# A change to a kernel

A Trainium2 kernel in raw Bass. Each change is traced through the code before it is run; then its result is given, and at the end why.

## The inputs

From the reference program:

~~~python
D_MODEL = 1024
BATCH = 1
SEQ = 512
DEPTH = 2
DEC_BATCH = 8
DEC_SEQ = 8
PAST_LEN = 4096
PAGE_SIZE = 128
N_META = 16
D_MIX = D_MODEL
D_A = D_MIX // 2
D_R = D_MIX - D_A
H_A = 4
DK = D_A // H_A
DV = D_A // H_A
CHUNK = 64
CONV_W = 4
NB_R = 8
BW_R = D_R // NB_R
C_RG = 8.0
D_FF = ((8 * D_MODEL // 3 + 127) // 128) * 128
D_IN = 4 * D_A + 2 * H_A + 2 * D_R
EPS = 1e-6
kernel_name = "hymba_deltanet_rglru_macaron_step"
_drawn_inputs = setup_inputs
def setup_inputs(seed: int = 0) -> dict:
    key = jax.random.key(seed)
    ks = iter(jax.random.split(key, 48))
    f32 = jnp.float32
    def nrm(shape, scale):
        return jax.random.normal(next(ks), shape, f32) * scale
    def gain(shape):
        return 1.0 + nrm(shape, 0.02)
    a_log = jnp.log(jax.random.uniform(next(ks), (DEPTH, H_A), f32, 1.0, 16.0))
    dtv = jnp.exp(jax.random.uniform(next(ks), (DEPTH, H_A), f32, math.log(1e-3), math.log(1e-1)))
    dt_bias = dtv + jnp.log(-jnp.expm1(-dtv))
    a_c = jax.random.uniform(next(ks), (DEPTH, D_R), f32, 0.9, 0.999)
    a_base = a_c ** (1.0 / C_RG)
    lru_lambda = jnp.log(a_base) - jnp.log1p(-a_base)
    return {
        'x_prompt': nrm((BATCH, SEQ, D_MODEL), 1.0),
        'x_sample': nrm((DEC_BATCH, DEC_SEQ, D_MODEL), 1.0),
        'state_delta': nrm((DEPTH, DEC_BATCH, H_A, DK, DV), 0.1),
        'state_delta_conv': nrm((DEPTH, DEC_BATCH, CONV_W - 1, 3 * D_A), 1.0),
        'state_lru': nrm((DEPTH, DEC_BATCH, D_R), 0.5),
        'state_lru_conv': nrm((DEPTH, DEC_BATCH, CONV_W - 1, D_R), 1.0),
        'meta_tokens': nrm((N_META, D_MODEL), 1.0),
        'norm_ffn1': gain((DEPTH, D_MODEL)),
        'w_ffn1_gate': nrm((DEPTH, D_MODEL, D_FF), D_MODEL ** -0.5),
        'w_ffn1_up': nrm((DEPTH, D_MODEL, D_FF), D_MODEL ** -0.5),
        'w_ffn1_down': nrm((DEPTH, D_FF, D_MODEL), D_FF ** -0.5),
        'norm_mix': gain((DEPTH, D_MODEL)),
        'w_in': nrm((DEPTH, D_MODEL, D_IN), D_MODEL ** -0.5),
        'conv_qkv': nrm((DEPTH, CONV_W, 3 * D_A), CONV_W ** -0.5),
        'a_log': a_log,
        'dt_bias': dt_bias,
        'norm_delta_out': gain((DEPTH, DV)),
        'conv_lru_w': nrm((DEPTH, CONV_W, D_R), CONV_W ** -0.5),
        'conv_lru_b': nrm((DEPTH, D_R), 0.01),
        'w_rgate': nrm((DEPTH, NB_R, BW_R, BW_R), BW_R ** -0.5),
        'b_rgate': nrm((DEPTH, D_R), 0.01),
        'w_igate': nrm((DEPTH, NB_R, BW_R, BW_R), BW_R ** -0.5),
        'b_igate': nrm((DEPTH, D_R), 0.01),
        'lru_lambda': lru_lambda,
        'w_out': nrm((DEPTH, D_MIX, D_MODEL), D_MIX ** -0.5),
        'norm_ffn2': gain((DEPTH, D_MODEL)),
        'w_ffn2_gate': nrm((DEPTH, D_MODEL, D_FF), D_MODEL ** -0.5),
        'w_ffn2_up': nrm((DEPTH, D_MODEL, D_FF), D_MODEL ** -0.5),
        'w_ffn2_down': nrm((DEPTH, D_FF, D_MODEL), D_FF ** -0.5),
        'norm_final': gain((D_MODEL,)),
    }
def setup_inputs(seed=0):
    import zlib
    import numpy as np
    out = dict(_drawn_inputs(seed))
    spreads = {}
    factors = {'norm_ffn1': 3.668,
     'norm_delta_out': 20.856,
     'b_rgate': 24.457,
     'b_igate': 8.0,
     'norm_ffn2': 5.239,
     'norm_final': 8.561}
    for name, (base, spread) in spreads.items():
        noise = np.random.default_rng([zlib.crc32(name.encode()), seed]).standard_normal(out[name].shape)
        drawn = base * np.exp(spread * noise) if base else spread * noise
        out[name] = __import__('jax').numpy.asarray(drawn.astype(out[name].dtype))
    for name, factor in factors.items():
        out[name] = (out[name] * factor).astype(out[name].dtype)
    return out
~~~

## The kernel

This version passes the check below. Parts that the changes do not touch are left out, as marked.

~~~python
from contextlib import ExitStack
import numpy as np
import concourse.bass as bass
from concourse import mybir
F32 = mybir.dt.float32
F32R = mybir.dt.float32r
ACT = mybir.ActivationFunctionType
ALU = mybir.AluOpType
P = 128
DEPTH, D, SEQ, N_META = 2, 1024, 512, 16
SEQS, SLEN = 8, 8
TP = N_META + SEQ
TS = SEQS * SLEN
# ... lines 14 to 18 left out
H, DK, DR = 4, 128, 512
# ... lines 20 to 25 left out
CH = [TS, P, P, P, P, TP - 4 * P]
T0 = [TP, 0, P, 2 * P, 3 * P, 4 * P]
NCH = len(CH)
LEVELS = [[2, 4]] + [[2, 4, 8, 16, 32, 64]] * 4 + [[2, 4, 8]]
# ... lines 30 to 34 left out
M_TRI, M_TRIS, M_GT, M_GTS, M_L1T, M_L2, M_L4, M_L8, M_L16, M_L32, M_L64, M_ID, M_ONE = range(13)
N_MASKS, IND = 13, slice(96, 104)
# ... lines 37 to 52 left out
def chunk_masks():
# ... lines 54 to 62 left out
    for s, at in LEVEL_MASK.items():
        m[at] = (row // (2 * s) == col // (2 * s)) & (row % (2 * s) >= s) & (col % (2 * s) < s)
    m[M_L1T] = (row // 2 == col // 2) & (col % 2 == 1) & (row % 2 == 0)
    m[M_ID] = row == col
# ... lines 67 to 69 left out
def build(nc, I, O):
# ... lines 71 to 75 left out
    with ctx:
# ... lines 77 to 79 left out
        with ExitStack() as st:
            y1, attn1, kdec1, vn1, r_s, v_new, o_s, qs = (
                sb(n, [P, H, P], F32, st) for n in ("y1", "attn1", "kdec1", "vn1", "r_s", "v_new", "o_s", "qs"))
            p_c, z_c = (sb(n, [P, H * P // 2], F32, st) for n in ("p_c", "z_c"))
# ... lines 84 to 96 left out
        mask = sb("mask", [P, N_MASKS, P])
# ... lines 98 to 117 left out
        with ExitStack() as st:
# ... lines 119 to 122 left out
            em, attn0, nt, z_m, y0 = (sb(n, [P, H, P], F32, st) for n in ("em", "attn0", "nt", "z_m", "y0"))
# ... lines 124 to 137 left out
        y_c, attn, kdec, vn_s = (y0, y1), (attn0, attn1), (kdec0, kdec1), (vn0, vn1)
        s0b = lt[:, :, :].rearrange("p a t -> p (a t)")[:, 0:2048].rearrange("p (h s d) -> p h s d", h=2, s=SEQS)
        vseg = cp[:, :, :].rearrange("p a t -> p (a t)")[:, 0:SEGS * P].rearrange("p (s d) -> p s d", s=SEGS)
        ks_t = acc[:, 0:4 * TS].rearrange("p (b k t) -> p b k t", b=2, k=2)
        pair = [ctx.enter_context(nc.psum_tensor(f"pair{n}", [P, 2, 512], F32)) for n in "ABCD"]
        PA0, PA1, PB0, PB1, PC0, PC1, PD0, PD1 = (pair[i // 2][:, i % 2, :] for i in range(8))
        w_loaded = [sem("w_loaded0"), sem("w_loaded1")]
        w_hi_done, w_lo_done, unit_done = (sem(n) for n in (
            "w_hi_done", "w_lo_done", "unit_done"))
        silu_done, prod_done, mid_hi_done, mid_done = (sem(n) for n in (
            "silu_done", "prod_done", "mid_hi_done", "mid_done"))
        h_hi_done, h_done, sq_hi_done, sq_done, ss_used = (sem(n) for n in (
            "h_hi_done", "h_done", "sq_hi_done", "sq_done", "ss_used"))
        rms_done, rstd_done, init_done = (sem(n) for n in (
            "rms_done", "rstd_done", "init_done"))
        x_loaded, gain_loaded, mask_loaded, small_loaded, s0a_loaded, s0b_loaded = (sem(n) for n in (
            "x_loaded", "gain_loaded", "mask_loaded", "small_loaded", "s0a_loaded", "s0b_loaded"))
        states_out, y_out, y_stored = (sem(n) for n in (
            "states_out", "y_out", "y_stored"))
        pad_done, conv_step, conv_done, kqv_done = (sem(n) for n in (
            "pad_done", "conv_step", "conv_done", "kqv_done"))
        wba_hi_done, wba_done, lg_done, lg_scaled, logit_done, kq_sq_done, kq_sum_done = (sem(n) for n in (
            "wba_hi_done", "wba_done", "lg_done", "lg_scaled", "logit_done", "kq_sq_done", "kq_sum_done"))
        tok_d, tok_a, gsum_done, gexp_done = (sem(n) for n in (
            "tok_d", "tok_a", "gsum_done", "gexp_done"))
        gelu_done, ri_done, lru_a, lru_d, silu_z_done = (sem(n) for n in (
            "gelu_done", "ri_done", "lru_a", "lru_d", "silu_z_done"))
        grhs_done, dt_done, em_done, emm_done, kq_done = (sem(n) for n in (
            "grhs_done", "dt_done", "em_done", "emm_done", "kq_done"))
        kt_done, vt_done, kdec_done, vscaled_done, nt_done, attn_done = (sem(n) for n in (
            "kt_done", "vt_done", "kdec_done", "vscaled_done", "nt_done", "attn_done"))
        y0_tmp, y0_done, z0_done, z_init, nz_done, p_done, zp_done, z_upd, zt_done, y_upd = (sem(n) for n in (
            "y0_tmp", "y0_done", "z0_done", "z_init", "nz_done", "p_done", "zp_done", "z_upd", "zt_done", "y_upd"))
        ks_done, qs_done, qs_scaled, r_done, zr_done, vnew_done, av_done, kv_done, s_done = (sem(n) for n in (
            "ks_done", "qs_done", "qs_scaled", "r_done", "zr_done", "vnew_done", "av_done", "kv_done", "s_done"))
        o_done, o_sq_done, o_step, o_rms_done, on_done, ot_done, og_done = (sem(n) for n in (
            "o_done", "o_sq_done", "o_step", "o_rms_done", "on_done", "ot_done", "og_done"))
        seg_done, kst_done, kstt_done, vseg_done, segkv_done, seg_s_done = (sem(n) for n in (
            "seg_done", "kst_done", "kstt_done", "vseg_done", "segkv_done", "seg_s_done"))
        oy_hi_done, oy_done = (sem(n) for n in (
            "oy_hi_done", "oy_done"))
        taken = [sem("taken" + n) for n in "ABCD"]
        block = ctx.enter_context(nc.Block())
# ... lines 181 to 186 stand in the diff
            return ap.unsqueeze(1).to_broadcast([ap.shape[0], n, ap.shape[1]])
        def cols(pr):
            return pair[pr][:, :, 0:HALF]
        def tiles(ap):
            return ap.rearrange("p (a t) -> p a t", a=2)
        def seq(ap, n=SEQS):
            return ap.rearrange("p (b t) -> p b t", b=n)
        def samples(buf, first, n):
            return seq(buf[:, SAMP0:PAD])[:, :, first:first + n]
        def xc(c):
            return s0a[:, :, :, :].rearrange("p h s d -> p (h s d)")[:, (c % 3) * T:(c % 3 + 1) * T]
        def head(t, n, m):
            return t[0:n, :, 0:m]
        def bank(b, n, m):
            return b[0:n, 0:H * m].rearrange("p (h m) -> p h m", h=H)
        def lower(ap, s):
            return ap.rearrange("p h (b t) -> p h b t", t=2 * s)[:, :, :, 0:s]
        def packed(b, n, s):
            return b[0:n, 0:H * n // 2].rearrange("p (h b t) -> p h b t", h=H, t=s)
        def tok_e(c, n, after):
            if c == 0:
                return e_gs[0:n, after * H:(after + 1) * H]
            if c == NCH - 1:
                return e_gt[0:n, after * H:(after + 1) * H]
            return e_g[0:n, after * 16 + (c - 1) * H:after * 16 + c * H]
        def seg_state(h, s):
            return (s0a if h < 2 else s0b)[:, h % 2, s, :]
        PARTS = ((P, slice(1, 5)), (CH[0], slice(0, 1)), (CH[5], slice(5, 6)))
        @block.sync
        def _(eng):
            for k in range(KT):
                eng.dma_start(x[:, k, :], I["xT"][k]).then_inc(x_loaded, 16)
            eng.sem_inc(w_lo_done, 2)
            def load(u, pairs, src, at, n):
                with eng.Fori(0, pairs) as it:
                    for s in range(2):
                        eng.wait_ge(w_lo_done, u + it * 2 + (s + 1))
                        eng.dma_start(w_raw[:, s, 0:n], src[at + it * 2 + s]).then_inc(w_loaded[s], 16)
            def ffn(l, f):
                u = l * U_LAYER + B_FFN[f]
                load(u, FA, I["wgu"], l * (4 * FT) + f * 2 * FT, KT * P)
                load(u + 2 * FA, KT // 2, I["wda"], l * (2 * KT) + f * KT, FA * P)
                load(u + (2 * FA + KT), FB, I["wgu"], l * (4 * FT) + (f * 2 * FT + 2 * FA), KT * P)
                load(u + (2 * FT + KT), KT // 2, I["wdb"], l * (2 * KT) + f * KT, FB * P)
            with eng.Fori(0, DEPTH) as l:
                ffn(l, 0)
                load(l * U_LAYER + B_MIX, U_MIX // 2, I["win"], l * U_MIX, KT * P)
                load(l * U_LAYER + B_OUT, U_OUT // 2, I["wout"], l * U_OUT, KT * P)
                ffn(l, 1)
            for k in range(KT):
                eng.wait_ge(y_out, k + 1)
                eng.dma_start(O["y"][k], x[:, k, :]).then_inc(y_stored, 16)
            eng.wait_ge(y_stored, 16 * KT)
            eng.wait_ge(states_out, DEPTH * 16 * 5)
        @block.gpsimd
        def _(eng):
            count = eng.alloc_register("awaited_count")
            def apart(sem, value):
                eng.reg_mov(count, value)
                eng.wait_ge(mask_loaded, 16)
                eng.wait_ge(sem, count)
            eng.dma_start(gain0[:, :], I["gain0"]).then_inc(gain_loaded, 16)
            eng.dma_start(mask[:, :, :], I["mask"]).then_inc(mask_loaded, 16)
            with eng.Fori(0, DEPTH) as l:
                eng.wait_ge(rstd_done, l * NORMS + 1)
                for dst, name in ((vec[:, :], "vec"), (w_ba[:, :], "wba"), (w_ri[:, :, :, :], "wri"),
                                  (conv_hist[:, :, :, :], "chist"), (lru_h0[:, :, :], "lru0")):
                    eng.dma_start(dst, I[name][l]).then_inc(small_loaded, 16)
                u = l * U_LAYER + B_MIX
                with eng.Fori(0, U_MIX // 2) as it:
                    for s in range(2):
# ... lines 258 to 264 stand in the diff
                def spread(c):
                    n = CH[c]
                    if c:
                        eng.wait_ge(dt_done, l * NCH + c)
                    tri = bh(mask[0:n, M_TRIS if c == 0 else M_TRI, 0:n], H)
                    eng.tensor_tensor(head(gr_hi, n, n), tri, bc(g_hi[0:n, c, :].bitcast(F32), n), ALU.mult)
                    eng.tensor_tensor(head(gr_lo, n, n), tri, bc(g_lo[0:n, c, :], n), ALU.mult).then_inc(grhs_done, 1)
                spread(0)
                apart(lru_d, l * (4 * LRU_D) + 4 * LRU_D + 1)
                eng.dma_start(s0a[:, :, :, :], I["s0"][l * 2]).then_inc(s0a_loaded, 16)
                eng.dma_start(s0b, I["s0"][l * 2 + 1]).then_inc(s0b_loaded, 16)
                eng.dma_start(O["conv"][l], conv_new[:, :, :]).then_inc(states_out, 16)
                eng.dma_start(O["lru"][l], lru_new[:, :, :]).then_inc(states_out, 16)
                spread(1)
                spread(2)
                apart(seg_s_done, l * H + H)
                eng.dma_start(O["ds"][l * 2], s0a[:, :, :, :]).then_inc(states_out, 16)
                eng.dma_start(O["ds"][l * 2 + 1], s0b).then_inc(states_out, 16)
                for c in range(3, NCH):
                    spread(c)
                apart(s_done, l * NCH + NCH)
                eng.dma_start(O["dp"][l], s_p[:, :, :]).then_inc(states_out, 16)
        @block.scalar
        def _(eng):
            eng.sem_inc(unit_done, 2)
            eng.sem_inc(ss_used, 2)
            eng.sem_inc(kqv_done, 1)
            def split(u, s, n):
                eng.wait_ge(w_loaded[s], u * 8 + (16 - 8 * s))
                eng.wait_ge(unit_done, u + 1)
                eng.activation(w_hi[:, s, 0:n], w_raw[:, s, 0:n], ACT.Copy).then_inc(w_hi_done, 1)
            def new_x(m, s, gain, nsq):
                eng.wait_ge(ss_used, nsq + 1)
                eng.activation(sq[:, s, :], x[:, m, :], ACT.Square)
                eng.activation(sq_hi[:, s, :], x[:, m, :], ACT.Square).then_inc(sq_hi_done, 1)
                eng.activation(h_hi[:, m, :], x[:, m, :], ACT.Copy, scale=gain).then_inc(h_hi_done, 1)
            def root(norm):
                eng.wait_ge(ss_used, norm * KT + (KT + 2))
                eng.activation(tiles(rms[:, :]), cols(3), ACT.Sqrt, bias=eps[:, 0:1], scale=1.0 / D).then_inc(rms_done, 1)
            def gate_up(u, ab, tg, n, prev):
                def gate(use, s):
                    eng.wait_ge(taken[s], use + 2)
                    eng.activation(silu_s[:, s, :], gate_s[:, s, :], ACT.Silu).then_inc(silu_done, 1)
                def up(t, k, s):
                    eng.wait_ge(prod_done, t + 1)
                    eng.activation(mid_hi[:, k, :], prod[:, s, :], ACT.Copy).then_inc(mid_hi_done, 1)
# ... lines 311 to 345 left out
            def mix(l, prev):
# ... lines 347 to 359 left out
                def w_ba_high():
                    eng.activation(w_ba_hi[:, :], w_ba[:, :], ACT.Copy).then_inc(wba_hi_done, 1)
# ... lines 362 to 371 left out
                def tok2():
                    eng.wait_ge(gsum_done, l + 1)
                    eng.activation(e_g[:, :], PD0[:, 0:32], ACT.Exp)
                    eng.activation(e_gs[0:CH[0], :], PD0[0:CH[0], 32:40], ACT.Exp)
                    eng.activation(e_gt[0:CH[5], :], PD0[0:CH[5], 40:48], ACT.Exp)
                    eng.activation(e_last[:, :], PD0[:, 48:48 + SUM_G], ACT.Exp).then_inc(gexp_done, 1)
# ... lines 378 to 408 left out
                    elif n < 22:
                        if n % 2:
                            evac_gate((n - 14) // 2)
                    else:
                        evac_z(n - 22)
                    if n == 14:
                        squares()
                    if n == 15:
                        tok1()
                    if n == 17:
                        tok2()
                    if n >= 18:
                        (lru_2 if n % 2 else lru_1)((n - 18) // 2)
                for c in range(NCH + 1):
                    if c < NCH:
                        decays(l, c)
                    if c:
                        scale_qs(l, c - 1)
                    if c < NCH:
                        first_z(l, c)
                        new_y(l, c, 0)
                    if c:
                        o_squares(l, c - 1)
                    if c < NCH:
                        new_y(l, c, 1)
                    if c:
                        o_root(l, c - 1)
                    if c < NCH:
                        for k in range(2, len(LEVELS[c])):
                            new_y(l, c, k)
                eng.wait_ge(og_done, l * NCH + NCH)
                for j in range(KT):
                    eng.activation(mid_hi[:, j, :], kqv[:, 8 + j, :] if j < 4 else y_s[:, j - 4, :], ACT.Copy).then_inc(oy_hi_done, 1)
            def decays(l, c):
                n = CH[c]
                eng.wait_ge(dt_done, l * NCH + c + 1)
                eng.activation(head(em, n, n), bank(PD0, n, n), ACT.Exp).then_inc(em_done, 1)
            def first_z(l, c):
                n = CH[c]
                eng.wait_ge(z0_done, l * NCH + c + 1)
                eng.activation(packed(z_c, n, LEVELS[c][0]), lower(bank(PC0, n, n), LEVELS[c][0]), ACT.Copy)
# ... lines 450 to 457 stand in the diff
                    for h in range(H):
                        eng.wait_ge(seg_done, l * H + (h + 1))
                        if h >= 2:
                            eng.wait_ge(kstt_done, l * H + (h - 1))
                        eng.activation(ks_t[:, h % 2, :, :], (PB0, PB1)[h % 2][:, 0:2 * n].rearrange("p (k t) -> p k t", k=2), ACT.Copy).then_inc(kst_done, 1)
                    eng.wait_ge(kstt_done, l * H + H)
                else:
                    eng.wait_ge(qs_done, l * (NCH - 1) + c)
                for h in range(H):
                    ins = eng.activation(qs[0:n, h, :], PA1[0:n, h * P:(h + 1) * P], ACT.Copy, scale=tok_e(c, n, 0)[:, h:h + 1])
                ins.then_inc(qs_scaled, 1)
            def o_squares(l, c):
                n = CH[c]
                eng.wait_ge(o_done, l * NCH + c + 1)
                for h in range(H):
                    ins = eng.activation(qs[0:n, h, :], o_s[0:n, h, :], ACT.Square, accum_out=o_ss[0:n, h:h + 1])
                ins.then_inc(o_sq_done, 1)
            def o_root(l, c):
                n = CH[c]
                eng.wait_ge(o_step, l * (3 * NCH) + (3 * c + 1))
                eng.activation(o_rms[0:n, :], o_ms[0:n, :], ACT.Sqrt, bias=eps[0:n, 0:1]).then_inc(o_rms_done, 1)
            eng.wait_ge(gain_loaded, 16)
            eng.wait_ge(x_loaded, 16 * KT)
            eng.wait_ge(init_done, 1)
            for k in range(KT):
                new_x(k, k % 2, gain0[:, k:k + 1], k)
            root(0)
            with eng.Fori(0, DEPTH) as l:
                t = ffn(l, 0, lambda s: None)
                mix(l, t)
                t = to_x(l * U_LAYER + B_OUT, l * AB_LAYER + AB_OUT, KT * P, l * NORMS + 2, V_N2, lambda s: None)
                t(0)
                t(1)
                root(l * NORMS + 2)
                eng.wait_ge(states_out, l * (16 * 5) + 16 * 5)
                t = ffn(l, 1, lambda s: None)
                t(0)
                t(1)
                root(l * NORMS + 3)
        @block.vector
        def _(eng):
            def split(u, s, n):
                eng.wait_ge(w_hi_done, u + 1)
                eng.tensor_tensor(w_lo[:, s, 0:n], w_raw[:, s, 0:n], w_hi[:, s, 0:n].bitcast(F32), ALU.subtract).then_inc(w_lo_done, 1)
            def h_low(m, gain, nh):
                eng.wait_ge(h_hi_done, nh + 1)
                eng.scalar_tensor_tensor(h_lo[:, m, :], x[:, m, :], gain, h_hi[:, m, :].bitcast(F32), ALU.mult, ALU.subtract).then_inc(h_done, 1)
            def new_x(m, s, gain, nsq):
                eng.wait_ge(sq_hi_done, nsq + 1)
                eng.tensor_tensor(sq_lo[:, s, :], sq[:, s, :], sq_hi[:, s, :].bitcast(F32), ALU.subtract).then_inc(sq_done, 1)
# ... lines 508 to 512 left out
            def gate_up(u, ab, cd, tg, n, prev):
# ... lines 514 to 516 left out
                def up(v, use, t, k, s):
# ... lines 518 to 523 left out
                    eng.tensor_tensor(mid_lo[:, k, :], prod[:, s, :], mid_hi[:, k, :].bitcast(F32), ALU.subtract).then_inc(mid_done, 1)
# ... lines 525 to 562 left out
            def mix(l, prev):
# ... lines 564 to 603 left out
                def tok1a():
                    lp = PC0[:, 0:NCH * 8].rearrange("p (c j) -> p c j", c=NCH)
# ... lines 606 to 614 left out
                def tok1b():
# ... lines 616 to 633 left out
                    eng.tensor_tensor(g_lo[:, :, :], g[:, :, :], g_hi[:, :, :].bitcast(F32), ALU.subtract)
                    step(eng.tensor_tensor(g_seg[0:TS, :, :], bc(mask[0:TS, M_GTS, IND], H), bh(g[0:TS, 0, :], SEGS), ALU.mult))
                    assert count[0] == T_G
                def tok2():
                    kp = PC1[:, 0:NCH * 8].rearrange("p (c j) -> p c j", c=NCH)
                    eng.wait_ge(kq_sum_done, l + 1)
# ... lines 640 to 680 left out
                eng.tensor_tensor(w_ba_lo[:, :], w_ba[:, :], w_ba_hi[:, :].bitcast(F32), ALU.subtract).then_inc(wba_done, 1)
# ... lines 682 to 686 left out
                for m in range(12, U_MIX):
# ... lines 688 to 696 left out
                    else:
                        if m == 20:
                            eng.wait_ge(kq_sum_done, l + 1)
# ... lines 700 to 724 left out
                    level(l, c, 1)
                    if old:
                        o_mean(l, c - 1)
                    level(l, c, 2)
                    if old:
                        o_norm(l, c - 1)
                    level(l, c, 3)
                    if old:
                        o_gate(l, c - 1)
                    level(l, c, 4)
                    level(l, c, 5)
                for j in range(KT):
                    eng.wait_ge(oy_hi_done, l * KT + (j + 1))
                    eng.tensor_tensor(mid_lo[:, j, :], kqv[:, 8 + j, :] if j < 4 else y_s[:, j - 4, :],
                                      mid_hi[:, j, :].bitcast(F32), ALU.subtract).then_inc(oy_done, 1)
            def tk(name, c):
                return tok[name][0:CH[c], c, :]
            def decays(l, c):
                n, lc = CH[c], l * NCH + c
                tri = bh(mask[0:n, M_TRIS if c == 0 else M_TRI, 0:n], H)
                eng.wait_ge(em_done, lc + 1)
                eng.tensor_tensor(head(em, n, n), head(em, n, n), tri, ALU.mult).then_inc(emm_done, 1)
            def start(l, c):
                n, lc, y = CH[c], l * NCH + c, y_c[c % 2]
                eng.wait_ge(emm_done, lc + 1)
                eng.wait_ge(kq_done, lc + 1)
                for h in range(H):
                    ins = eng.scalar_tensor_tensor(nt[0:n, h, 0:n], PC0[0:n, h * n:(h + 1) * n], tok["bk2"][0:n, c, h:h + 1],
                                                   em[0:n, h, 0:n], ALU.mult, ALU.mult)
                ins.then_inc(nt_done, 1)
                eng.wait_ge(nt_done, lc + 1)
                eng.tensor_tensor(head(y, n, n), head(nt, n, n), bh(mask[0:n, M_L1T, 0:n], H), ALU.mult).then_inc(y0_tmp, 1)
                eng.wait_ge(y0_tmp, lc + 1)
                eng.tensor_tensor(head(y, n, n), bh(mask[0:n, M_ID, 0:n], H), head(y, n, n), ALU.subtract).then_inc(y0_done, 1)
                eng.tensor_tensor(head(attn[c % 2], n, n), bank(PC1, n, n), head(em, n, n), ALU.mult).then_inc(attn_done, 1)
                eng.wait_ge(kt_done, lc + 1)
                eng.tensor_tensor(kdec[c % 2][0:n, :, :], bank(PD1, n, P), bc(tok_e(c, n, 1), P), ALU.mult).then_inc(kdec_done, 1)
            def scale_v(l, c):
                n, lc = CH[c], l * NCH + c
                eng.wait_ge(vt_done, lc + 1)
                eng.tensor_tensor(vn_s[c % 2][0:n, :, :], bank(PD0, n, P), bc(tk("nk", c), P), ALU.mult).then_inc(vscaled_done, 1)
# ... lines 766 to 783 stand in the diff
                    eng.wait_ge(kstt_done, l * H + H)
                else:
                    eng.wait_ge(ks_done, l * (NCH - 1) + c)
                eng.wait_ge(vscaled_done, lc + 1)
                for h in range(H):
                    ins = eng.scalar_tensor_tensor(r_s[0:n, h, :], PA0[0:n, h * P:(h + 1) * P], tok_e(c, n, 0)[:, h:h + 1],
                                                   vn_s[c % 2][0:n, h, :], ALU.mult, ALU.subtract)
                ins.then_inc(r_done, 1)
            def new_v(l, c):
                n, lc = CH[c], l * NCH + c
                eng.wait_ge(zr_done, lc + 1)
                eng.tensor_tensor(v_new[0:n, :, :], bank(PB0, n, P), bc(tk("nb", c), P), ALU.mult).then_inc(vnew_done, 1)
            def update(l, c):
                n, lc = CH[c], l * NCH + c
                if c:
                    eng.wait_ge(kv_done, l * (NCH - 1) + c)
                    for h in range(H):
                        at = (c - 1) * H + h
                        ins = eng.scalar_tensor_tensor(s_p[:, h, :], s_p[:, h, :], e_last[:, at:at + 1],
                                                       PB1[:, h * P:(h + 1) * P], ALU.mult, ALU.add)
                    ins.then_inc(s_done, 1)
                    eng.wait_ge(s_done, l * NCH + (c + 1))
                eng.wait_ge(av_done, lc + 1)
                eng.wait_ge(qs_scaled, lc + 1)
                eng.tensor_tensor(o_s[0:n, :, :], qs[0:n, :, :], bank(PA0, n, P), ALU.add).then_inc(o_done, 1)
                if c == 0:
                    eng.wait_ge(vnew_done, lc + 1)
                    segments(l, 0)
            def o_mean(l, c):
                n = CH[c]
                eng.wait_ge(o_sq_done, l * NCH + c + 1)
                eng.scalar_tensor_tensor(o_ms[0:n, :], o_ss[0:n, :], 1.0 / DK, tk("rq2", c), ALU.mult, ALU.mult).then_inc(o_step, 1)
                if c == 0:
                    segments(l, 1)
            def o_norm(l, c):
                n, lc, st = CH[c], l * NCH + c, l * (3 * NCH) + 3 * c
                eng.wait_ge(o_rms_done, lc + 1)
                eng.reciprocal(o_rec[0:n, :], o_rms[0:n, :]).then_inc(o_step, 1)
                eng.wait_ge(o_step, st + 2)
                eng.tensor_tensor(o_fac[0:n, :], o_rec[0:n, :], tk("rq", c), ALU.mult).then_inc(o_step, 1)
                eng.wait_ge(o_step, st + 3)
                eng.tensor_tensor(o_s[0:n, :, :], o_s[0:n, :, :], bc(o_fac[0:n, :], P), ALU.mult).then_inc(on_done, 1)
                if c == 0:
                    segments(l, 2)
            def o_gate(l, c):
                n, t0 = CH[c], T0[c]
                eng.wait_ge(ot_done, l * NCH + c + 1)
                eng.scalar_tensor_tensor(kqv[:, 8:12, t0:t0 + n], bank(PA1, P, n), vec[:, V_ON:V_ON + 1],
# ... lines 832 to 834 left out
            def segments(l, h):
                n, i = CH[0], l * H + (h + 1)
                eng.tensor_tensor(vseg[0:n, :, :], bh(v_new[0:n, h, :], SEGS), bc(mask[0:n, M_GTS, IND], P), ALU.mult).then_inc(vseg_done, 1)
                eng.wait_ge(segkv_done, i)
                for s in range(SEGS):
                    at = (NCH - 1) * H + s * H + h
                    ins = eng.scalar_tensor_tensor(seg_state(h, s), seg_state(h, s), e_last[:, at:at + 1],
# ... lines 842 to 851 left out
            eng.tensor_copy(ones_r[:, :], mask[:, M_ONE, :]).then_inc(init_done, 1)
# ... lines 853 to 872 left out
        def _(eng):
            def product(pr, s, nk, hi, lo, u, each=None):
                eng.wait_ge(w_lo_done, u + 3)
                for k in range(nk):
                    if each:
                        each(k)
                    w = slice(k * P, (k + 1) * P)
# ... lines 880 to 922 left out
            def mix(l, last_squares):
# ... lines 924 to 942 left out
                def turn_logits():
                    eng.wait_ge(lg_scaled, l + 1)
                    for c in range(NCH):
                        n, t0 = CH[c], T0[c]
                        ins = eng.matmul(PC0[0:n, c * 8:c * 8 + 8], z_s[0:8, 0, t0:t0 + n], mask[0:8, M_ID, 0:8], start=True, stop=True)
                    ins.then_inc(logit_done, 1)
                def kq_sums():
                    for j in range(8):
                        eng.wait_ge(kq_sq_done, l * 8 + (j + 1))
                        for c in range(NCH):
                            n, t0 = CH[c], T0[c]
                            ins = eng.matmul(PC1[0:n, c * 8 + j:c * 8 + j + 1], (sq_k if j < 4 else sq_q)[:, j % 4, t0:t0 + n],
                                             mask[:, M_ONE, 0:1], start=True, stop=True)
                    ins.then_inc(kq_sum_done, 1)
                def g_sums():
                    g, ns, nr = tok["g"], CH[0], CH[5]
                    eng.wait_ge(tok_d, l * TOK_D + T_G)
                    g4 = g[:, 1:5, :].rearrange("p c h -> p (c h)")
                    mm = lambda out, a, b: eng.matmul(out, a, b, start=True, stop=True)
                    mm(PD0[:, 0:16], mask[:, M_TRI, :], g4)
                    mm(PD0[:, 16:32], mask[:, M_GT, :], g4)
                    mm(PD0[0:ns, 32:36], mask[0:ns, M_TRIS, 0:ns], g[0:ns, 0, :])
                    mm(PD0[0:ns, 36:40], mask[0:ns, M_GTS, 0:ns], g[0:ns, 0, :])
                    mm(PD0[0:nr, 40:44], mask[0:nr, M_TRI, 0:nr], g[0:nr, 5, :])
                    mm(PD0[0:nr, 44:48], mask[0:nr, M_GT, 0:nr], g[0:nr, 5, :])
                    mm(PD0[:, 48:64], mask[:, M_ONE, :], g4)
                    mm(PD0[:, 64:68], mask[0:nr, M_ONE, :], g[0:nr, 5, :])
                    mm(PD0[:, 68:68 + SEGS * H], mask[0:ns, M_ONE, :], g_seg[0:ns, :, :].rearrange("p s h -> p (s h)")).then_inc(gsum_done, 1)
# ... lines 971 to 988 left out
                        kq_sums()
                        g_sums()
                    if n >= 16 and n % 2 == 0:
                        ri((n - 16) // 2)
                for c in range(NCH + 1):
                    new, old = c < NCH, c > 0
                    if new:
                        start(l, c)
                    if old:
                        old_state(l, c - 1)
                    if new:
                        first_z(l, c)
                    if old:
                        z_r(l, c - 1)
                    level(l, c, 0)
                    if old:
                        update(l, c - 1)
                    level(l, c, 1)
                    if c == 1:
                        segments(l, 1)
                    level(l, c, 2)
                    if c == 1:
                        segments(l, 2)
                    level(l, c, 3)
                    if old:
                        o_turned(l, c - 1)
                    level(l, c, 4)
                    level(l, c, 5)
                    if new:
                        turn_z(l, c, len(LEVELS[c]) - 1)
            count = eng.alloc_register("awaited_count")
            def wait(c, sem, value):
                if CH[c] < P:
                    eng.reg_mov(count, value)
                    eng.wait_ge(init_done, 2)
                    value = count
                eng.wait_ge(sem, value)
            def mm(out, a, b):
                return eng.matmul(out, a, b, start=True, stop=True)
            def start(l, c):
                n, lc, t0 = CH[c], l * NCH + c, T0[c]
                tt = slice(t0, t0 + n)
# ... lines 1031 to 1037 stand in the diff
                    ins = mm(PC1[0:n, h * n:(h + 1) * n], kqv[:, 4 + h, tt], kqv[:, 8 + h, tt])
                ins.then_inc(kq_done, 1)
                wait(c, grhs_done, lc + 1)
                for part in (gr_hi, gr_lo):
                    ins = eng.matmul(bank(PD0, n, n), after_r[0:n, c == 0, 0:n], head(part, n, n), start=part is gr_hi, stop=part is gr_lo)
                ins.then_inc(dt_done, 1)
                for h in range(H):
                    ins = eng.transpose(PD1[0:n, h * P:(h + 1) * P], kqv[:, 4 + h, tt], mask[:, M_ID, :])
                ins.then_inc(kt_done, 1)
            def first_z(l, c):
                n, lc, t0 = CH[c], l * NCH + c, T0[c]
                wait(c, em_done, lc + 1)
                for h in range(H):
                    ins = eng.transpose(PD0[0:n, h * P:(h + 1) * P], kqv[:, h, t0:t0 + n], mask[:, M_ID, :])
                ins.then_inc(vt_done, 1)
                wait(c, y0_done, lc + 1)
                for h in range(H):
                    ins = eng.transpose(PC0[0:n, h * n:(h + 1) * n], y_c[c % 2][0:n, h, 0:n], mask[0:n, M_ID, 0:n])
                ins.then_inc(z0_done, 1)
# ... lines 1057 to 1063 stand in the diff
                else:
# ... lines 1065 to 1089 stand in the diff
                    wait(c, s_done, l * NCH + c)
                    wait(c, og_done, l * NCH + c)
                    for h in range(H):
                        ins = mm(PA0[0:n, h * P:(h + 1) * P], kqv[:, 4 + h, t0:t0 + n], s_p[:, h, :])
                    ins.then_inc(ks_done, 1)
                    for h in range(H):
                        ins = mm(PA1[0:n, h * P:(h + 1) * P], kqv[:, 8 + h, t0:t0 + n], s_p[:, h, :])
                    ins.then_inc(qs_done, 1)
                    return
                wait(c, s0a_loaded, l * 16 + 16)
                wait(c, s0b_loaded, l * 16 + 16)
                def turn_head(h):
                    wait(c, kst_done, l * H + (h + 1))
                    eng.transpose(PA0[0:n, h * P:(h + 1) * P], ks_t[:, h % 2, 0, :], mask[:, M_ID, :])
                    eng.transpose(PA1[0:n, h * P:(h + 1) * P], ks_t[:, h % 2, 1, :], mask[:, M_ID, :]).then_inc(kstt_done, 1)
                for h in range(H):
                    out = (PB0, PB1)[h % 2][:, 0:2 * n].rearrange("p (k t) -> p k t", k=2)
                    for s in range(SEGS):
                        a, b = s * SLEN, (s + 1) * SLEN
                        ins = mm(out[:, :, a:b], seg_state(h, s), kqv[:, 4 + h:9 + h:4, t0 + a:t0 + b])
                    ins.then_inc(seg_done, 1)
                    if h:
                        turn_head(h - 1)
                turn_head(3)
# ... lines 1114 to 1120 stand in the diff
            def update(l, c):
                n = CH[c]
                wait(c, vnew_done, l * NCH + c + 1)
                if c:
                    for h in range(H):
                        ins = mm(PB1[:, h * P:(h + 1) * P], kdec[c % 2][0:n, h, :], v_new[0:n, h, :])
                    ins.then_inc(kv_done, 1)
                for h in range(H):
                    ins = mm(PA0[0:n, h * P:(h + 1) * P], attn[c % 2][0:n, h, 0:n], v_new[0:n, h, :])
                ins.then_inc(av_done, 1)
                if c == 0:
                    segments(l, 0)
            def segments(l, h):
                i, n = l * H + (h + 1), CH[0]
                wait(0, vseg_done, i)
                if h:
                    wait(0, seg_s_done, i - 1)
                mm(PB0[:, :], kdec[0][0:n, h, :], vseg[0:n, 0:4, :])
                mm(PB1[:, :], kdec[0][0:n, h, :], vseg[0:n, 4:8, :]).then_inc(segkv_done, 1)
            def o_turned(l, c):
                n = CH[c]
                wait(c, on_done, l * NCH + c + 1)
                for h in range(H):
                    ins = eng.transpose(PA1[:, h * n:(h + 1) * n], o_s[0:n, h, :], mask[0:n, M_ID, 0:n])
                ins.then_inc(ot_done, 1)
                if c == 0:
                    segments(l, 3)
            eng.wait_ge(init_done, 2)
            for k in range(KT):
                squares(k % 2, k, k == 0, k == KT - 1)
            with eng.Fori(0, DEPTH) as l:
                t = ffn(l, 0, l * NORMS)
                mix(l, t)
                t = to_x(l * U_LAYER + B_OUT, l * AB_LAYER + AB_OUT, KT, l * NORMS + 2,
                         lambda k: eng.wait_ge(oy_done, l * KT + (k + 1)))
                t()
                t = ffn(l, 1, l * NORMS + 2)
                t()
_OUTS = {"y": (KT, P, T), "conv": (DEPTH, P, 16, 27), "lru": (DEPTH, P, 4, 9), "dp": (DEPTH, P, H, P), "ds": (DEPTH * 2, P, 2, SEQS, P)}
def _units(w, m_tiles):
    rows = w.shape[0]
    return w.reshape(rows // P, P, m_tiles, P).transpose(2, 1, 0, 3).reshape(m_tiles, P, rows)
# ... lines 1163 to 1166 left out
def _layout(a):
# ... lines 1168 to 1171 left out
    for l in range(DEPTH):
# ... lines 1173 to 1175 left out
        after = n1[l + 1] if l + 1 < DEPTH else a["norm_final"]
# ... lines 1177 to 1185 left out
        for g, name in enumerate(("w_rgate", "w_igate")):
            for b in range(8):
                r = slice((b % 2) * 64, (b % 2 + 1) * 64)
# ... lines 1189 to 1203 left out
    return {"xT": x.T.reshape(KT, P, T), "gain0": _per_tile(n1[0]), "mask": chunk_masks(), "vec": np.stack(vec),
# ... lines 1205 to 1223 left out
    I = {n[3:]: nc.dram_tensor(n, v.shape, mybir.dt.from_np(v.dtype), kind="ExternalInput").ap() for n, v in arrays.items()}
# ... lines 1225 to 1228 left out
~~~

## The check

Each version is built for the chip and then run in the instruction-level simulator with its race detector on. The run must end, and the outputs must be finite and agree with the reference within bounds. A version can fail by a data race, a semaphore race, a deadlock, NaN or inf, wrong values, a read of memory that it has not written, or a refusal by the build. The simulator fills memory that was never written with NaN and refuses most reads of bytes that still belong to an earlier tile.

## Change 1, to the kernel above

~~~diff
--- before.py
+++ after.py
@@ -181,6 +181,8 @@
         def lv(c, k):
             return sum(len(LEVELS[i]) for i in range(c)) + k
         LV = lv(NCH, 0)
+        def at(l, c, k, g):
+            return l * (2 * LV) + (2 * lv(c, k) + g + 1)
         def bc(ap, n):
             return ap.unsqueeze(2).to_broadcast([ap.shape[0], ap.shape[1], n])
         def bh(ap, n):
@@ -258,7 +260,7 @@
                         eng.wait_ge(w_hi_done, u + it * 2 + (s + 1))
                         eng.tensor_tensor(w_lo[:, s, 0:KT * P], w_raw[:, s, 0:KT * P],
                                           w_hi[:, s, 0:KT * P].bitcast(F32), ALU.subtract).then_inc(w_lo_done, 1)
-                eng.wait_ge(kq_sum_done, l + 1)
+                apart(kq_sum_done, l + 1)
                 eng.tensor_copy(after_r[:, 0, :], mask[:, M_GT, :])
                 eng.tensor_copy(after_r[:, 1, :], mask[:, M_GTS, :])
                 eng.wait_ge(tok_d, l * TOK_D + T_G)
@@ -450,8 +452,10 @@
                 eng.activation(head(z_m, n, n), bank(PC0, n, n), ACT.Copy).then_inc(z_init, 1)
             def new_y(l, c, k):
                 n = CH[c]
-                eng.wait_ge(zt_done, l * LV + (lv(c, k) + 1))
-                eng.activation(head(y_c[c % 2], n, n), bank(PD0, n, n), ACT.Copy).then_inc(y_upd, 1)
+                for g in range(2):
+                    hs = slice(2 * g, 2 * g + 2)
+                    eng.wait_ge(zt_done, at(l, c, k, g))
+                    eng.activation(y_c[c % 2][0:n, hs, 0:n], bank((PD0, PD1)[g], n, n)[:, hs], ACT.Copy).then_inc(y_upd, 1)
             def scale_qs(l, c):
                 n = CH[c]
                 if c == 0:
@@ -766,18 +770,22 @@
             def level(l, c, k):
                 if c == NCH or k >= len(LEVELS[c]):
                     return
-                n, s, i = CH[c], LEVELS[c][k], l * LV + (lv(c, k) + 1)
-                eng.wait_ge(nz_done, i)
+                n, s = CH[c], LEVELS[c][k]
                 m = mask[0:n, LEVEL_MASK[s], 0:n].rearrange("p (b t) -> p b t", t=2 * s)[:, :, 0:s]
-                eng.tensor_tensor(packed(p_c, n, s), packed(PC0, n, s),
-                                  m.unsqueeze(1).to_broadcast([n, H, n // (2 * s), s]), ALU.mult).then_inc(p_done, 1)
-                if k == 0:
-                    eng.wait_ge(z_init, l * NCH + c + 1)
-                else:
-                    eng.wait_ge(z_upd, i - 1)
-                eng.wait_ge(zp_done, i)
-                z = lower(head(z_m, n, n), s)
-                eng.tensor_tensor(z, z, packed(PC1, n, s), ALU.subtract).then_inc(z_upd, 1)
+                for g in range(2):
+                    hs = slice(2 * g, 2 * g + 2)
+                    eng.wait_ge(nz_done, at(l, c, k, g))
+                    eng.tensor_tensor(packed(p_c, n, s)[:, hs], packed((PC0, PC1)[g], n, s)[:, hs],
+                                      m.unsqueeze(1).to_broadcast([n, 2, n // (2 * s), s]), ALU.mult).then_inc(p_done, 1)
+                for g in range(2):
+                    hs = slice(2 * g, 2 * g + 2)
+                    if k == 0:
+                        eng.wait_ge(z_init, l * NCH + c + 1)
+                    else:
+                        eng.wait_ge(z_upd, at(l, c, k - 1, g))
+                    eng.wait_ge(zp_done, at(l, c, k, g))
+                    z = lower(head(z_m, n, n), s)[:, hs]
+                    eng.tensor_tensor(z, z, packed((PC0, PC1)[g], n, s)[:, hs], ALU.subtract).then_inc(z_upd, 1)
             def residual(l, c):
                 n, lc = CH[c], l * NCH + c
                 if c == 0:
@@ -1031,7 +1039,7 @@
                 if c == 0:
                     wait(c, lru_a, l * (4 * LRU_A) + (3 * LRU_A + 2))
                 else:
-                    wait(c, y_upd, l * LV + lv(c, 0))
+                    wait(c, y_upd, l * (2 * LV) + 2 * lv(c, 0))
                 for h in range(H):
                     mm(PC0[0:n, h * n:(h + 1) * n], kqv[:, 4 + h, tt], kqv[:, 4 + h, tt])
                 for h in range(H):
@@ -1057,7 +1065,7 @@
             def level(l, c, k):
                 if c == NCH or k >= len(LEVELS[c]):
                     return
-                n, s, i = CH[c], LEVELS[c][k], l * LV + (lv(c, k) + 1)
+                n, s = CH[c], LEVELS[c][k]
                 if k:
                     turn_z(l, c, k - 1)
                     z = lower(head(z_m, n, n), s)
@@ -1065,25 +1073,28 @@
                     wait(c, z_init, l * NCH + c + 1)
                     wait(c, attn_done, l * NCH + c + 1)
                     z = packed(z_c, n, s)
-                for h in range(H):
-                    ins = mm(packed(PC0, n, s)[:, h], nt[0:n, h, 0:n], z[:, h])
-                ins.then_inc(nz_done, 1)
-                wait(c, p_done, i)
-                if k:
-                    wait(c, y_upd, i - 1)
-                for h in range(H):
-                    ins = mm(packed(PC1, n, s)[:, h], y_c[c % 2][0:n, h, 0:n], packed(p_c, n, s)[:, h])
-                ins.then_inc(zp_done, 1)
+                for g in range(2):
+                    for h in (2 * g, 2 * g + 1):
+                        ins = mm(packed((PC0, PC1)[g], n, s)[:, h], nt[0:n, h, 0:n], z[:, h])
+                    ins.then_inc(nz_done, 1)
+                for g in range(2):
+                    wait(c, p_done, at(l, c, k, g))
+                    if k:
+                        wait(c, y_upd, at(l, c, k - 1, g))
+                    for h in (2 * g, 2 * g + 1):
+                        ins = mm(packed((PC0, PC1)[g], n, s)[:, h], y_c[c % 2][0:n, h, 0:n], packed(p_c, n, s)[:, h])
+                    ins.then_inc(zp_done, 1)
             def turn_z(l, c, k):
-                n, i = CH[c], l * LV + (lv(c, k) + 1)
-                wait(c, z_upd, i)
-                if k:
-                    wait(c, y_upd, i - 1)
-                else:
-                    wait(c, vscaled_done, l * NCH + c + 1)
-                for h in range(H):
-                    ins = eng.transpose(PD0[0:n, h * n:(h + 1) * n], z_m[0:n, h, 0:n], mask[0:n, M_ID, 0:n])
-                ins.then_inc(zt_done, 1)
+                n = CH[c]
+                for g in range(2):
+                    wait(c, z_upd, at(l, c, k, g))
+                    if k:
+                        wait(c, y_upd, at(l, c, k - 1, g))
+                    else:
+                        wait(c, (vscaled_done, kdec_done)[g], l * NCH + c + 1)
+                    for h in (2 * g, 2 * g + 1):
+                        ins = eng.transpose((PD0, PD1)[g][0:n, h * n:(h + 1) * n], z_m[0:n, h, 0:n], mask[0:n, M_ID, 0:n])
+                    ins.then_inc(zt_done, 1)
             def old_state(l, c):
                 n, t0 = CH[c], T0[c]
                 if c:
@@ -1114,7 +1125,7 @@
             def z_r(l, c):
                 n = CH[c]
                 wait(c, r_done, l * NCH + c + 1)
-                wait(c, y_upd, l * LV + lv(c + 1, 0))
+                wait(c, y_upd, l * (2 * LV) + 2 * lv(c + 1, 0))
                 for h in range(H):
                     ins = mm(PB0[0:n, h * P:(h + 1) * P], y_c[c % 2][0:n, h, 0:n], r_s[0:n, h, :])
                 ins.then_inc(zr_done, 1)
~~~

### Trace

1. Hunks in order.
 - `at(l, c, k, g)`: new counter helper.
 - gpsimd: the `kq_sum_done` wait goes through `apart`, adding `mask_loaded`.
 - scalar `new_y`: two halves, from PD0 heads 0–1 and PD1 heads 2–3, each waiting `zt_done` and incrementing `y_upd`.
 - vector `level`: two `p_c` halves, then two `z_m` halves, from PC0 and PC1.
 - tensor `start`: `y_upd` count doubled.
 - tensor `level`: both products of half g use PC0 or PC1.
 - tensor `turn_z`: PD0/PD1 by half, with `kdec_done` new at k=0.
 - tensor `z_r`: `y_upd` count doubled.

2. Counts. `LEVELS` has lengths 2, 4, 4, 4, 4, 3, so lv runs 0, 2, 6, 10, 14, 18 and LV = 21. A layer gives 42 increments on each of `nz_done`, `p_done`, `zp_done`, `z_upd`, `zt_done`, `y_upd`. The printed list must be recounted: `[[2, 4, 8, 16, 32, 64]] * 4` has six entries.

3. Correction: lengths are 2, 6, 6, 6, 6, 3, lv is 0, 2, 8, 14, 20, 26, and LV = 29, so 58 increments a layer. First trip, l=0 c=0: at(0,0,0,0)=1, at(0,0,0,1)=2, at(0,0,1,0)=3. Middle, c=3 k=2: 2*16+1 = 33 and 34. Last, l=1 c=5 k=2: 58+2*28+1 = 115 and 116. Each semaphore is incremented by one engine in g order inside k order, so the values match. `start` for c waits 2*lv(c,0), which is exactly everything before chunk c. `z_r(l, 5)` waits l*58+58, the full layer.

4. Is `at` shadowed? `update` and `segments` assign their own `at`, and `load` has a parameter of that name; none of those calls the helper. Vector `level` does not assign it. Dropped `i` is not used in the new bodies of `level` or `turn_z`; `segments` has its own.

5. PC0 and PC1 at k=0. The half-1 `nz` product now writes PC1 early. Previous content: `kq_done` products read by `attn`. The line `wait(c, attn_done, l * NCH + c + 1)` stands before both products. PC0 was read by scalar `first_z`; `wait(c, z_init, ...)` covers that, the `z_init` activation being last on the strictly FIFO scalar queue.

6. PC0 within one level. Tensor writes nz half 0 to PC0, nz half 1 to PC1. Vector waits `nz_done` at g=0, reads PC0 and increments `p_done`. Tensor overwrites PC0 only after `p_done` at(…,0), while vector may be reading PC1: different banks. Half 1 likewise waits `p_done` at(…,1). Vector then reads PC0 after `zp_done` g=0 while tensor writes PC1. No engine pair meets in a bank.

7. PC0 across levels. At k=1 tensor calls `turn_z(l, c, 0)`, which waits `z_upd` for both halves before any nz product. Both z subtractions have finished reading, so both banks are free. For the next chunk `start` waits all `y_upd`, which follow `zt_done`, which follow `z_upd`.

8. `start=True` on each product clears bits over the bank; does that hurt the other head in it? The Trainium skill's PSUM page says only bits are cleared, not data, and each product here is a one-shot overwrite. Two heads in a bank at offsets h*n/2 keep their values; `packed(...)[:, hs]` reads those same offsets: n=128 gives heads 2, 3 at columns 128–255.

9. `p_c`. Vector writes half g for level k+1; the reader was `zp` (k, g). Vector waited `zp_done` for both halves of k before its subtractions, so the reads are over. The head stride n/2 does not depend on s. Halves are contiguous and disjoint, so vector writing half 1 while tensor reads half 0 shares no bytes.

10. `z_m`. Can the subtraction for half 0 land while nz half 1 still reads? It writes heads 0–1; nz half 1 reads heads 2–3. Its own half was read by nz half 0, earlier in program order than zp half 0, and the skill's TensorE page says matmuls start and complete in program order. The k=0 path reads `z_c` instead. The write after write on one engine waits `z_upd` at(k-1, g), or `z_init`.

11. Does `turn_z` half 0 transpose heads being written? It waits `z_upd` g=0; vector may then be writing heads 2–3, which are other bytes. Next level's writes to heads 0–1 need `zp_done` of k+1, issued after these transposes.

12. `y_c`. `zp(k, g)` waits `y_upd` at(k-1, g) and reads only heads 2g, 2g+1. `new_y(k, 0)` waits `zt_done` of (k,0), which tensor issues after both zp halves of k, so the old values are consumed. At k=0 tensor reads y from `start`, ordered by the wait on `y0_done` in `first_z`. The scalar write does not race the vector's initial write, through the same chain.

13. PD1 is new territory. Before the levels it holds the transposed k, read by vector into `kdec`. `turn_z` at k=0, g=1 waits `kdec_done` l*NCH+c+1, and that single increment sits on the last PD1 read. PD0 keeps `vscaled_done`. For k>0, `wait(c, y_upd, at(l, c, k - 1, g))` frees each bank. Next chunk's PD0 and PD1 writes come after the full `y_upd` wait. Other printed work in these levels uses PA and PB: `update`, `segments`, `o_turned`, `z_r`, `old_state`.

14. Cycle check. Tensor: nz0, nz1, zp0, zp1, t0, t1. Vector: p0, p1, z0, z1. Scalar: y0, y1. p0 needs nz0; zp0 needs p0; z0 needs zp0; t0 needs z0; y0 needs t0; next zp0 needs y0. Every edge points forward. `kdec` is produced inside vector `start`, needing only `kt_done` from tensor `start`. The vector loop's first lines are left out, but the new k=0 wait relies on an operation in `start`, which also makes `nt` for that level.

15. Operands. Vector operands are [n, 2, blocks, s], matching the mask broadcast [n, 2, n//(2s), s], with one PSUM input each, as the rule of at most one requires. Scalar reads [n, 2, n]. With n=16, s=8: [16, 2, 1, 8]. All start at partition 0, and outputs stay within a 512-column bank.

16. gpsimd `apart`: `mask_loaded` reaches 16 once from the earlier DMA on this queue, then `kq_sum_done` l+1 is awaited. `count` is rewritten before each use. It only adds order ahead of the `mask` copies.

17. Forecast: no fault appears. The riskiest access is the half-1 transpose into PD1 at k=0, closed by `(vscaled_done, kdec_done)[g]`; next is the reuse of PC0 inside a level, closed by `p_done` per half. Left-out lines keep some doubt. The version is expected to pass.

Verdict before the run: it passes the check (chance of passing: 88 in 100).

### Result

The version passed the check.

## Why change 1 passed

A near version failed with a data race:

~~~text
PsumBankConflict: PSUM bank conflict (core 0): DVE READ(pairC) and the earlier PE WRITE(pairC) both use PSUM bank 4, partitions 0-31, and nothing orders them: the earlier instruction is PE instruction #4537 and engine DVE is only synchronized with PE instructions through #4535.
Prior Instruction I-7769 :  PE Matmult out=[dt.float32@pairC_set+96:[[1024, 64], [1, 32]]] in=[dt.float32@z_c_set+96:[[256, 64], [1, 32]], dt.float32@nt_set+384:[[512, 64], [1, 64]]] start_tensor_calc=True stop_tensor_calc=True tile_size=(64, 64) tile_position=(0, 0)  update:S[nz_done]++1
[cut]
~~~

From that version to this one (the hunks that bear on the fault; 4 others are left out):

~~~diff
--- before.py
+++ after.py
@@ -776,5 +776,5 @@
                     hs = slice(2 * g, 2 * g + 2)
                     eng.wait_ge(nz_done, at(l, c, k, g))
-                    eng.tensor_tensor(packed(p_c, n, s)[:, hs], packed(PC0, n, s)[:, hs],
+                    eng.tensor_tensor(packed(p_c, n, s)[:, hs], packed((PC0, PC1)[g], n, s)[:, hs],
                                       m.unsqueeze(1).to_broadcast([n, 2, n // (2 * s), s]), ALU.mult).then_inc(p_done, 1)
                 for g in range(2):
@@ -1076,5 +1076,5 @@
                 for g in range(2):
                     for h in (2 * g, 2 * g + 1):
-                        ins = mm(packed(PC0, n, s)[:, h], nt[0:n, h, 0:n], z[:, h])
+                        ins = mm(packed((PC0, PC1)[g], n, s)[:, h], nt[0:n, h, 0:n], z[:, h])
                     ins.then_inc(nz_done, 1)
                 for g in range(2):
~~~

The easiest break is splitting one wait into two while both halves stay in one PSUM bank. `nz_done` for half 0 lets the vector engine read heads 0–1 while the tensor engine still writes heads 2–3.

The near version had exactly that: vector read `packed(PC0, n, s)[:, hs]` and tensor wrote `mm(packed(PC0, n, s)[:, h], ...)`. Its message names PE #4537, writing `pairC_set+96` from `nt_set+384`. With n=64 that is head 3 (3·32 and 3·128), and reading `z_c` makes it k=0 of chunk 0. DVE is synchronized only through #4535, likely head 1, whose increment ends half 0. The message names the DVE read only as pairC, bank 4; the likely pair is the half-0 `p_c` product.

The columns differ, yet they conflict. The message applies bank and partitions 0–31, and the Trainium skill's PSUM page states the same rule by bank and quadrant, disjoint columns included.

In the passing version `packed((PC0, PC1)[g], n, s)`, on both the write and the read, puts half 1 in PC1, bank 5, so the unordered pair never shares a bank. PC1 is free then because `wait(c, attn_done, l * NCH + c + 1)` precedes the products. How either version behaves on a chip: not run.

The trace in hindsight. The forecast was right. Step 6 decided it: it puts nz half 0 in PC0 and nz half 1 in PC1 and concludes "No engine pair meets in a bank"; step 5 closed the early PC1 write.

False steps:
- Step 2, "LV = 21" and "42 increments": the lengths 2, 6, 6, 6, 6, 3 give 29 and 58, as step 3 corrects.
- Step 9, "waited `zp_done` for both halves of k before its subtractions": half 1's wait comes after half 0's subtraction. Both still precede the next `p_c` write.
- Step 14, "needing only `kt_done` from tensor `start`": vector `start` first waits `emm_done` and `kq_done`, the latter also from tensor `start`. The order stays acyclic.

Step 14 leaned partly on left-out vector loop lines; the pass settles that doubt for the simulator.

To carry over. When a change splits a semaphore by halves so that a reader starts while the writer goes on, check that the halves lie in different PSUM banks, since disjoint columns of one bank and quadrant still conflict.
